# A change to a kernel

A Trainium2 kernel in raw Bass for eight cores. Each change is traced through the code before it is run; then its result is given, and at the end why.

## The inputs

From the reference program:

~~~python
D_MODEL = 2048
BATCH = 1
SEQ = 16384
DEPTH = 1
HEAD_DIM = 128
HEADS_PER_GROUP = 8
DILATION_GROUPS = ((128, 1), (512, 4), (2048, 16))
N_GROUPS = len(DILATION_GROUPS)
N_QKV_HEADS = N_GROUPS * HEADS_PER_GROUP
ATTN_QKV_WIDTH = N_QKV_HEADS * HEAD_DIM
ATTN_OUT_WIDTH = HEADS_PER_GROUP * HEAD_DIM
ROT_DIM = HEAD_DIM // 4
ROPE_THETA = 500000.0
CONV_WIDTH = D_MODEL
CONV_K = 3
EPS = 1e-6
SPLIT_SIZES = (ATTN_QKV_WIDTH, ATTN_QKV_WIDTH, ATTN_QKV_WIDTH, ATTN_OUT_WIDTH,
               CONV_WIDTH, CONV_WIDTH, CONV_WIDTH, CONV_WIDTH,
               D_MODEL, D_MODEL)
PROJ_WIDTH = sum(SPLIT_SIZES)
SPLIT_POINTS = tuple(int(s) for s in np.cumsum(SPLIT_SIZES)[:-1])
NEG_INF = -1e30
kernel_name = "hybrid_dilated_attn_shortconv_gated_merge"
def setup_inputs(seed: int = 0) -> dict:
    key = jax.random.key(seed)
    ks = jax.random.split(key, 13)
    f32 = jnp.float32
    x = jax.random.normal(ks[0], (BATCH, SEQ, D_MODEL), f32)
    c = jax.random.normal(ks[1], (BATCH, D_MODEL), f32)
    offset = jax.random.randint(ks[2], (BATCH, 1), 0, 1024, dtype=jnp.int32)
    positions = (jnp.arange(SEQ, dtype=jnp.int32)[None, :] + offset).astype(jnp.int32)
    g_pre = 1.0 + 0.05 * jax.random.normal(ks[3], (DEPTH, D_MODEL), f32)
    w_ada = 0.5 * D_MODEL ** -0.5 * jax.random.normal(ks[4], (DEPTH, D_MODEL, 3 * D_MODEL), f32)
    b_ada = 0.02 * jax.random.normal(ks[5], (DEPTH, 3 * D_MODEL), f32)
    w_in = D_MODEL ** -0.5 * jax.random.normal(ks[6], (DEPTH, D_MODEL, PROJ_WIDTH), f32)
    conv_w = CONV_K ** -0.5 * jax.random.normal(ks[7], (DEPTH, CONV_K, CONV_WIDTH), f32)
    w_attn_o = ATTN_OUT_WIDTH ** -0.5 * jax.random.normal(ks[8], (DEPTH, ATTN_OUT_WIDTH, D_MODEL), f32)
    w_conv_o = CONV_WIDTH ** -0.5 * jax.random.normal(ks[9], (DEPTH, CONV_WIDTH, D_MODEL), f32)
    w_o = D_MODEL ** -0.5 * jax.random.normal(ks[10], (DEPTH, D_MODEL, D_MODEL), f32)
    g_post = 1.0 + 0.05 * jax.random.normal(ks[11], (DEPTH, D_MODEL), f32)
    return {"x": x, "c": c, "positions": positions, "g_pre": g_pre, "w_ada": w_ada,
            "b_ada": b_ada, "w_in": w_in, "conv_w": conv_w, "w_attn_o": w_attn_o,
            "w_conv_o": w_conv_o, "w_o": w_o, "g_post": g_post}
~~~

## The kernel

This version passes the check below. Parts that the changes do not touch are left out, as marked.

~~~python
from contextlib import ExitStack
import numpy as np
import concourse.bass as bass
import concourse.mybir as mybir
from concourse.bass_utils import run_bass_kernel_spmd
F32 = mybir.dt.float32
BF16 = mybir.dt.bfloat16
I32 = mybir.dt.int32
U8 = mybir.dt.uint8
AF = mybir.ActivationFunctionType
ALU = mybir.AluOpType
AX = mybir.AxisListType.X
ESZ = {F32: 4, BF16: 2, I32: 4, U8: 1}
NCORES = 8
D = 2048
SEQ = 16384
TOK = SEQ // NCORES
HALO = 2048
KC = D // 128
EPS = 1e-6
CELL = 256
KB = 1024
SBUF_BYTES = 207 * KB
CF_GPRE = 0
CF_BADA = 16
CF_C = 48
CF_CONVW = 64
CF_INVF = 112
CF_ONE = 113
CF_HV = 114
CF_EPS = 115
NCF = 116
GEN = (0, 1, 2, 3)
HIB = (4, 5, 6, 7)
ALLB = (0, 1, 2, 3, 4, 5, 6, 7)
SBK = (4, 5)
PTB = 6
OBK = 7
GROUPS = (1, 0, 2)
HG = (128, 512, 2048)
B_Q, B_K, B_V, B_Z, B_CV, B_GA, B_GC, B_CO, B_WO = 0, 24, 48, 72, 80, 144, 160, 176, 192
NBLK = 208
ALLQ = 96
SCALE = float(128 ** -0.5)
def weight_units():
    us = []
    for base in (B_K, B_V):
        us += [[base + 16 + 4 * a + j for j in range(4)] for a in range(2)]
    for g in GROUPS:
        for base in (B_V, B_K, B_Q):
            us += [[base + 8 * g + 4 * a + j for j in range(4)] for a in range(2)]
    for hf in range(2):
        for c in range(16):
            us.append([B_CV + 4 * c + j for j in range(4)])
            if c in (13, 14):
                us.append([B_Z + 4 * (c - 13) + j for j in range(4)])
        for f in range(16):
            us.append([("ao", f), B_GA + f, B_CO + f, B_GC + f])
    for n in range(4):
        us.append([B_WO + 4 * n + j for j in range(4)])
    return us
UNITS = weight_units()
NU = len(UNITS)
def unit_slot(u):
    if u < 4:
        return (0, 4, 8, 16)[u]
    if u >= NU - 2:
        return 8 + 4 * (u - (NU - 2))
    return 4 * (u % 2)
# ... lines 70 to 84 left out
    def put(self, k, **kw):
        self.items.append(dict(k=k, **kw))
    def use(self, pool):
        if isinstance(pool, int):
            b = pool
        else:
            i = self.rr.get(pool, 0)
            self.rr[pool] = (i + 1) % len(pool)
            b = pool[i]
        self.n_use += 1
        prev, self.bank_use[b] = self.bank_use[b], self.n_use
        return b, self.n_use, prev
    def ring(self, name, size):
        n = self.ring_n.get(name, 0)
        self.ring_n[name] = n + 1
        return n % size, n, (n - size if n >= size else None)
    def at(self, n, fn):
        self.events.setdefault(n, []).append(fn)
    def sub_tick(self):
        for fn in self.events.pop(self.tick_n, ()):
            fn()
        self.tick_n += 1
    def next_unit(self, first):
        u = self.u
        self.u += 1
        assert UNITS[u][0] == first, (u, UNITS[u], first)
        return u
    def weights(self, u, j):
        self.put("w", u=u, j=j)
    def used(self, u, j, last):
        self.block_used[u, j] = last
        if u in (2, 3):
            return
        nxt = u + 4 if u < 2 else u + 2
        if nxt < NU - 2:
            self.weights(nxt, j)
    def att_tick(self):
        for x in self.later:
            x[0] -= 1
        while self.later and self.later[0][0] <= 0:
            self.later.pop(0)[1]()
        i, m = divmod(self.apos, 3)
        if m == 0:
            if i < len(self.quads):
                ui, b = self.quads[i]
                self.put("scores", i=i, ui=ui, b=b, ps=[self.use(SBK[0]), self.use(SBK[1])])
            elif i < ALLQ:
                return
        elif m == 1:
            if 0 <= i - 2 < ALLQ:
                ui, b = self.quads[i - 2]
                self.put("av", i=i - 2, ui=ui, b=b, ps=self.use(OBK))
            if i < ALLQ:
                ui, b = self.quads[i]
                if ui % 8 < 7 and b == 1:
                    self.put("att_load", ui=ui + 1)
        elif 0 <= i - 1 < ALLQ:
            self.put("turn", i=i - 1, ps=self.use(PTB))
            if i < ALLQ:
                ui, b = self.quads[i]
                if ui % 8 < 7 and b == 2:
                    self.put("att_perm", ui=ui + 1)
        if i <= ALLQ + 1:
            self.apos += 1
def group_of(ui):
    return GROUPS[ui // 8], ui % 8
def x_buf(k):
    if k >= 16 or k % 4 < 2:
        return k % 2
    return k % 4 if k < 4 else 2 + k % 4
def x_before(k):
    return next((n for n in range(k - 1, -1, -1) if x_buf(n) == x_buf(k)), None)
def cond_part(n):
    if n < 16:
        return (n,), 2048, 2048
    h, m = divmod(n - 16, 8)
    return (2 * m, 2 * m + 1), 1024 * h, 1024
def make_order():
    o = Order()
    o.put("x", n=0)
    o.put("x", n=1)
# ... lines 166 to 195 left out
    ps = o.use(7)
    o.put("tr", T=0, p=7, ps=ps)
    o.put("ev", T=0, p=7, ps=ps)
    def prep(T, p):
        ps = o.use(HIB)
        o.put("tr", T=T, p=p, ps=ps)
        o.put("ev", T=T, p=p, ps=ps)
    def norm(k):
        o.put("norm", n=k)
        for k2 in range(k + 1, 32):
            if x_before(k2) == k:
                o.put("x", n=k2)
# ... lines 208 to 213 left out
        o.at(n0, lambda T=T: o.put("pos_h", T=T))
        o.at(n1, lambda T=T: o.put("tab_h", T=T))
# ... lines 216 to 220 left out
    for T, keys in ((0, True), (1, True), (0, False), (1, False), (2, True), (2, False), (3, True), (3, False)):
# ... lines 222 to 232 left out
        else:
            for ch in range(2):
                for s in range(4):
# ... lines 236 to 240 left out
                    o.sub_tick()
    def gate(i):
        if i == 0:
            o.put("gate_first")
            o.put("gate_load", kc=0)
        elif i < KC:
            o.put("gate_load", kc=i)
            o.put("gate_mul", kc=i - 1)
        elif i == KC:
            o.put("gate_mul", kc=KC - 1)
            o.put("gate_bias")
        elif i < KC + 5:
            o.put("gate_row", n=i - KC - 1, ps=o.use(HIB))
        else:
            o.put("gate_store")
    for i in range(KC + 6):
        o.at(94 + 2 * i, lambda i=i: gate(i))
    def own_tick():
        o.sub_tick()
        o.att_tick()
    def enqueue(gi):
        for h in range(8):
            for b in range(4):
                o.quads.append((8 * gi + h, b))
    for gi, g in enumerate(GROUPS):
        hn = (128, 512, 0)[g]
        for ch in range(2):
# ... lines 268 to 309 left out
    def conv(hf, c):
        u = o.next_unit(B_CV + 4 * c)
        zt, o.side = o.side, []
        def zstep():
            if zt:
                o.put("a_turn", ps=o.use(HIB), **zt.pop(0))
        halves = 3 if hf == 0 else 2
        for j in range(2):
            for x in range(halves):
                ps = o.use(GEN)
                o.put("feat", what="cc" if j == 0 else "cx", hf=hf, c=c, x=x, u=u, j=j, ps=ps, n=342 if hf == 0 else 512)
                if j == 0:
                    zstep()
                if hf == 1 or x != 1:
                    o.att_tick()
# ... lines 325 to 331 left out
                    zstep()
                o.att_tick()
            o.used(u, j, ps[1])
    def zunit(hf, ch):
        u = o.next_unit(B_Z + 4 * ch)
        late = []
        for s in range(2):
            o.put("o_load", hf=hf, ch=ch, s=s)
        for s in range(8):
            if s + 2 < 8:
                o.put("o_load", hf=hf, ch=ch, s=s + 2)
            T, s4 = divmod(8 * hf + s, 4)
            ps = o.use(GEN)
            o.put("tokm", what="z", T=4 + T, s=s4, u=u, ps=ps, hf=hf, ch=ch, zs=s)
            if len(late) >= 3:
                o.put("a_turn", ps=o.use(HIB), **late.pop(0))
            late.append(dict(hf=hf, ch=ch, s=s))
            o.att_tick()
        for j in range(4):
            o.used(u, j, ps[1])
        o.side += late
# ... lines 353 to 370 left out
    for hf in range(2):
# ... lines 372 to 404 left out
    def __init__(self, e, sem, sems, notes):
        self.e, self.sem, self.sems, self.notes = e, sem, sems, notes
        self.n = 0
        self.seen = {}
    def wait_ge(self, sem, value):
        if value > self.seen.get(sem, 0):
            self.seen[sem] = value
            self.e.wait_ge(self.sems[sem], value)
    def tick(self, *names):
        self.n += 1
        for name in names:
            self.notes[name] = (self.sem, self.n)
        return self.sems[self.sem], 1
    def own(self):
        return self.sem, self.n
class Transfers(Queue):
    def __init__(self, e, sems, notes, landed):
        Queue.__init__(self, e, None, sems, notes)
        self.landed = landed
    def land(self, sem, *names):
        self.landed[sem] = self.landed.get(sem, 0) + 16
        for name in names:
            self.notes[name] = (sem, self.landed[sem])
        return self.sems[sem], 16
class FirstPass(dict):
    def __missing__(self, name):
        return None, 0
def build(at):
    nc = bass.Bass("TRN2", target_bir_lowering=False)
    xin = nc.dram_tensor("xin", [HALO + TOK, D], F32, kind="ExternalInput").ap()
    pos_d = nc.dram_tensor("pos32", [128, HALO + TOK], I32, kind="ExternalInput").ap()
    cf_d = nc.dram_tensor("cstf", [128, NCF], F32, kind="ExternalInput").ap()
    id_d = nc.dram_tensor("ident", [128, 128], F32, kind="ExternalInput").ap()
    mk_d = nc.dram_tensor("masks", [128, 1024], F32, kind="ExternalInput").ap()
    bg_d = nc.dram_tensor("bgate", [1, D], F32, kind="ExternalInput").ap()
    gp_d = nc.dram_tensor("gpost", [128, D], F32, kind="ExternalInput").ap()
    wada_d = nc.dram_tensor("wada", [KC, 128, 3 * D], F32, kind="ExternalInput").ap()
    w_d = nc.dram_tensor("wblk", [NBLK, 128, KC * 128], F32, kind="ExternalInput").ap()
    wao_d = nc.dram_tensor("wao", [16, 128, 8 * 128], F32, kind="ExternalInput").ap()
    out_d = nc.dram_tensor("out", [TOK, D], F32, kind="ExternalOutput").ap()
    q_d = [nc.dram_tensor("qs%d" % g, [1024, TOK], BF16).ap() for g in range(3)]
    k_d = [nc.dram_tensor("ks%d" % g, [1024, TOK], BF16).ap() for g in range(3)]
    kh_d = [nc.dram_tensor("kh%d" % g, [1024, HG[g]], BF16).ap() for g in range(3)]
    v_d = [nc.dram_tensor("vs%d" % g, [TOK, 1024], BF16).ap() for g in range(3)]
    vh_d = [nc.dram_tensor("vh%d" % g, [HG[g], 1024], BF16).ap() for g in range(3)]
    o_d = [nc.dram_tensor("os%d" % g, [TOK, 1024], F32).ap() for g in range(3)]
    md_d = [nc.dram_tensor("md%d" % g, [TOK, 16], F32).ap() for g in range(3)]
    gg_d = nc.dram_tensor("ggs", [128, D], F32).ap()
    o = make_order()
    ORDER = o.items
    notes = {}
    landed = {}
    with ExitStack() as st:
        arena = st.enter_context(nc.sbuf_tensor("arena", [128, SBUF_BYTES], U8))
        PS = [st.enter_context(nc.psum_tensor("pb%d" % i, [128, 512], F32))[0:128, :] for i in range(8)]
        PSB = [p.bitcast(BF16) for p in PS]
        sems = {}
        def sem(name):
            sems[name] = st.enter_context(nc.semaphore("s_" + name))
        for name in ("pe_done", "act_done", "dve_done"):
            sem(name)
        for name in ("cf", "ident", "mask", "gpost", "bgate", "gg_out", "gg_in", "kh", "md_out", "md_in"):
            sem(name)
        for name, n in (("xt", 6), ("wada", 6), ("gw", 2), ("pos_h", 2), ("pos_o", 4), ("w", 20), ("kst1", 6), ("kst2", 3), ("kst3", 3), ("vst", 3),
                        ("qk", 2), ("v", 2), ("ost", 2), ("o_in", 3), ("res", 2), ("y", 6)):
            for i in range(n):
                sem("%s%d" % (name, i))
        def sb(lo, shape, dtype, parts=128):
            n = int(np.prod(shape)) * ESZ[dtype]
            assert lo + n <= SBUF_BYTES
            ap = arena[0:parts, lo:lo + n]
            if dtype != U8:
                ap = ap.bitcast(dtype)
            if len(shape) == 2:
                ap = ap.rearrange("p (a b) -> p a b", a=shape[0])
            elif len(shape) == 3:
                ap = ap.rearrange("p (a b c) -> p a b c", a=shape[0], b=shape[1])
            return ap
        class Region:
            def __init__(self, lo, end):
                self.p, self.end = lo, end
            def buf(self, shape, dtype, parts=128):
                lo = (self.p + CELL - 1) // CELL * CELL
                self.p = lo + int(np.prod(shape)) * ESZ[dtype]
                assert self.p <= self.end, "region overflow by %d" % (self.p - self.end)
                return sb(lo, shape, dtype, parts)
        rs = Region(0, 5 * KB)
        cf = rs.buf([NCF], F32)
        identB = rs.buf([128], BF16)
# ... lines 494 to 500 left out
        E0 = HT0 + 16 * KB
# ... lines 502 to 504 left out
        MI0 = GC0 + 32 * KB
        HX = sb(E0, [KC, 1026], BF16)
        O0, O3 = sb(HT0, [KC, 512], BF16), sb(O3B, [KC, 512], BF16)
        H3b = sb(GC0 + 16 * KB, [KC, 512], BF16)
        H = [O0, HX[:, :, 514:1026], O0, H3b, HX[:, :, 2:514], HX[:, :, 514:1026], O0, O3]
# ... lines 510 to 533 left out
        ost = [ra.buf([4, 128], F32) for _ in range(2)]
# ... lines 535 to 550 left out
        aT_lo = CV0 - 16 * KB
# ... lines 552 to 557 left out
        sg = [sb(CV0 + 2 * KB * i, [512], F32) for i in range(4)]
        gcT = sb(GC0, [KC, 1024], BF16)
        mT = [sb(MI0, [KC, 1024], BF16), sb(E0, [KC, 1024], BF16)]
        def mix_bufs(lo, end):
            r = Region(lo, end)
            return dict(o=[[r.buf([512], F32) for _ in range(3)] for _ in range(3)], sz=[r.buf([512], F32) for _ in range(3)],
                        a=[r.buf([512], BF16) for _ in range(4)], md=r.buf([3, 8, 16], F32), w=r.buf([3, 8, 8], F32), m=r.buf([8, 8], F32),
                        e=r.buf([3, 8, 8], F32))
        CB = [mix_bufs(MI0, aT_lo), mix_bufs(E0, E0 + 32 * KB)]
        ry = Region(MI0 + 32 * KB, SBUF_BYTES)
        yb = [sb(x, [D], F32) for x in (HT0, HT0 + 8 * KB, O3B, O3B + 8 * KB)] + [ry.buf([D], F32) for _ in range(2)]
        xo = [ry.buf([D], F32) for _ in range(2)]
        gg = ry.buf([D], F32)
        ssp = ry.buf([16, 4], F32)
        sst = [ry.buf([4], F32) for _ in range(2)]
        junk = ry.buf([512], BF16)
        def perm(g, T, dst):
            if g == 0:
                return dst[:, 512 * T:512 * T + 512], (lambda ap: ap)
            if g == 1:
                return dst[:, 512 * T:512 * T + 512].rearrange("p (r j) -> p r j", r=4), (lambda ap: ap.rearrange("p (j r) -> p r j", r=4))
            return (dst.rearrange("p (r i) -> p r i", r=16)[:, :, 32 * T:32 * T + 32], lambda ap: ap.rearrange("p (i r) -> p r i", r=16))
        def near_perm(g, dst):
            if g == 1:
                return dst.rearrange("p (r j) -> p r j", r=4), (lambda ap: ap.rearrange("p (j r) -> p r j", r=4))
            return dst[:, 0:HG[g]], (lambda ap: ap)
        def prev_of(g, t):
            if g == 0:
                return ("H", 0) if t == 0 else ("O", t - 1)
            if g == 1:
                return ("H", t) if t < 4 else ("O", t - 4)
            return ("H", t)
        def kv_views(ui, g, t):
            B = ua[ui % 2]
            kH = B["kH"] if g == 2 else khs[ui % 2]
            vH = B["vH"] if g == 2 else vhs[ui % 2]
            w, pt = prev_of(g, t)
            kp = (kH if w == "H" else B["kO"])[:, 128 * pt:128 * pt + 128]
            vp = (vH if w == "H" else B["vO"])[:, pt, :]
            return kp, vp, B["kO"][:, 128 * t:128 * t + 128], B["vO"][:, t, :], w == "H"
        def o_before(hf, ch, s):
            if s >= 3:
                return hf, ch, s - 3
            return (hf, 0, (6, 7, 5)[s]) if ch == 1 else None
        def tensor_program(e):
            q = Queue(e, "pe_done", sems, notes)
            def bank(ps):
                if ps[2] is not None:
                    q.wait_ge(*at["free", ps[2]])
                return PS[ps[0]]
            def tile_ready(T):
                q.wait_ge(*at["ev", T, 6])
                q.wait_ge(*at["ev", T, 7])
            for it in ORDER:
                k = it["k"]
                if k == "mod_sum":
# ... lines 614 to 616 left out
                    if h:
                        q.wait_ge(*at["free", "mod %d" % (h - 1)])
                    for i in ((range(16, 32), range(8), range(8, 16))[h]):
                        ins = e.matmul(PS[7][:, i:i + 1], lhsT=acc[:, 128 * i:128 * i + 128], rhs=cf[:, CF_ONE:CF_ONE + 1], start=True, stop=True)
                    ins.then_inc(*q.tick(("mod_sum", h)))
                elif k == "tr":
                    T, p, ps = it["T"], it["p"], it["ps"]
# ... lines 624 to 632 left out
                elif k == "feat":
# ... lines 634 to 666 left out
                    for kc in range(nk):
                        if what == "halo_k" and it["T"] == 0:
                            q.wait_ge(*at["ev", 0, kc // 2])
                        ins = e.matmul(pv, lhsT=wb[:, kc, :], rhs=rhs[:, kc, :], start=(kc == 0), stop=(kc == nk - 1))
                    ins.then_inc(*q.tick(*names))
                elif k == "tokm":
                    what, u, ps = it["what"], it["u"], it["ps"]
# ... lines 674 to 681 left out
                        if what == "halo_v" and s == 3:
                            names.append(("halo_v", it["T"], it["ch"]))
                    pv = bank(ps)
                    for kc in range(KC):
                        q.wait_ge(*at["w", u, kc // 4])
                        ins = e.matmul(pv, lhsT=lhs[:, kc, 128 * s:128 * s + 128], rhs=slotT[unit_slot(u) + kc // 4][:, kc % 4, :],
                                       start=(kc == 0), stop=(kc == KC - 1))
                    ins.then_inc(*q.tick(*names))
                elif k == "scores":
                    i, ui, b = it["i"], it["ui"], it["b"]
                    g, h = group_of(ui)
                    q.wait_ge(*at["qk", ui])
                    if g == 2:
                        q.wait_ge(*at["perm", ui])
                    for t4 in range(4):
# ... lines 697 to 705 left out
                        if t4 % 2 == 1:
                            ins.then_inc(*q.tick(("grp", ps[1]), ("scores", i)))
                elif k == "turn":
                    i, ps = it["i"], it["ps"]
# ... lines 710 to 716 left out
                elif k == "av":
# ... lines 718 to 722 left out
                    for t4 in range(4):
                        _, vp, _, vc, _ = kv_views(ui, g, 4 * b + t4)
                        for x, vv in enumerate((vp, vc)):
                            c0 = (t4 * 2 + x) * 128
                            ins = e.matmul(pv[:, 128 * t4:128 * t4 + 128], lhsT=ptb[i % 2][:, c0:c0 + 128], rhs=vv, start=(x == 0), stop=(x == 1))
                    ins.then_inc(*q.tick(("grp", ps[1]), ("av", i)))
                elif k == "gate_row":
                    n, ps = it["n"], it["ps"]
# ... lines 731 to 734 left out
                elif k == "a_turn":
                    hf, ch, s, ps = it["hf"], it["ch"], it["s"], it["ps"]
                    bank(ps)
                    q.wait_ge(*at["a", hf, ch, s])
                    for x in range(4):
                        ins = e.transpose(out=PSB[ps[0]][:, 128 * x:128 * x + 128], in_=CB[hf]["a"][s % 4][:, 128 * x:128 * x + 128], identity=identB)
                    ins.then_inc(*q.tick(("grp", ps[1]), ("a_turn", hf, ch, s)))
        def scalar_program(e):
            q = Queue(e, "act_done", sems, notes)
            def full(ps):
                q.wait_ge(*at["grp", ps[1]])
                return PS[ps[0]]
            for it in ORDER:
                k = it["k"]
                if k == "norm":
# ... lines 750 to 756 left out
                    elif T == 1:
                        q.wait_ge(*at["norm", kk - 4])
                    e.activation(out=xh_, in_=x_, func=AF.Square, accum_out=s_[:, 0:1]).then_inc(*q.tick())
                    q.wait_ge(*at["cf"])
                    q.wait_ge(*q.own())
                    e.activation(out=s_[:, 2:3], in_=s_[:, 0:1], func=AF.Sqrt, scale=1.0 / D, bias=cf[:, CF_EPS:CF_EPS + 1]).then_inc(*q.tick(("rms", kk)))
                elif k in ("tab_h", "tab_o"):
                    T = it["T"]
# ... lines 765 to 781 left out
                elif k == "feat":
# ... lines 783 to 807 left out
                    elif what == "cc":
# ... lines 809 to 819 left out
                        dst = ccf[:, 342 * x:342 * x + 342] if hf == 0 else ccs[x]
                        e.copy(out=dst, in_=pv[:, 0:n]).then_inc(*q.tick(("free", ps[1]), ("cc", hf, c, x)))
                    elif what == "zc":
                        hf, c, x = it["hf"], it["c"], it["x"]
                        pv = full(ps)
                        q.wait_ge(*at["cx", hf, c, 2 if hf == 0 else 1])
                        e.activation(out=ccs[x], in_=pv, func=AF.Silu).then_inc(*q.tick(("free", ps[1]), ("zc", hf, c, x)))
                    elif what in ("ga", "gc"):
                        hf, f, x = it["hf"], it["f"], it["x"]
# ... lines 829 to 831 left out
                        else:
                            q.wait_ge(*at["merged", hf, f - 1, x])
                        e.activation(out=sg[x if what == "ga" else 2 + x], in_=pv, func=AF.Sigmoid).then_inc(*q.tick(("free", ps[1]), (what + "_sig", hf, f, x)))
                elif k == "tokm":
                    what, ps = it["what"], it["ps"]
                    pv = full(ps)
                    if what in ("halo_v", "near_v", "own_v"):
                        if it["st"][2] is not None:
                            q.wait_ge(*at["stored", "vst", it["st"][2]])
                        e.copy(out=vst[it["st"][0]], in_=pv).then_inc(*q.tick(("free", ps[1]), ("staged", "vst", it["st"][1])))
                    elif what == "z":
                        hf, ch, s = it["hf"], it["ch"], it["zs"]
                        if o_before(hf, ch, s):
                            q.wait_ge(*at[("a",) + o_before(hf, ch, s)])
                        e.activation(out=CB[hf]["sz"][s % 3], in_=pv, func=AF.Silu).then_inc(*q.tick(("free", ps[1]), ("z_silu", hf, ch, s)))
                    else:
                        t, n = it["t"], it["n"]
                        if t >= 6:
                            q.wait_ge(*at["out", t - 6])
                        elif n == 0:
                            q.wait_ge(*at["md", 2])
                        e.copy(out=yb[t % 6][:, 512 * n:512 * n + 512], in_=pv).then_inc(*q.tick())
                        if t or n:
                            q.wait_ge(*squared)
                        e.activation(out=junk, in_=pv, func=AF.Square, accum_out=ssp[:, t, n:n + 1]).then_inc(*q.tick(("free", ps[1]), ("sq", t, n)))
                        squared = q.own()
                elif k == "scores":
                    i, ui, b = it["i"], it["ui"], it["b"]
# ... lines 860 to 863 left out
                    else:
                        q.wait_ge(*at["gg"])
                    for t4 in range(4):
                        e.activation(out=prb[(i % 2) * 4 + t4], in_=smb[t4 // 2][:, (t4 % 2) * 256:(t4 % 2) * 256 + 256], func=AF.Exp, scale=SCALE,
                                     bias=negm[i % 2][:, t4:t4 + 1], accum_out=md_sb[g][:, 4 * b + t4, h, 1:2]).then_inc(*q.tick(("exp", i, t4)))
                elif k == "av":
                    i, ps = it["i"], it["ps"]
                    pv = full(ps)
                    if i >= 2:
                        q.wait_ge(*at["ost", i - 2])
                    e.copy(out=ost[i % 2], in_=pv.rearrange("p (t d) -> p t d", t=4)).then_inc(*q.tick(("free", ps[1]), ("o", i)))
                elif k == "att_perm" and group_of(it["ui"])[0] == 2:
                    ui = it["ui"]
# ... lines 877 to 897 left out
        def vector_program(e):
            q = Queue(e, "dve_done", sems, notes)
            def full(ps):
                q.wait_ge(*at["grp", ps[1]])
                return PS[ps[0]]
            def tt(out, a, b, op, *names):
                e.tensor_tensor(out=out, in0=a, in1=b, op=op).then_inc(*q.tick(*names))
# ... lines 905 to 922 left out
            for it in ORDER:
# ... lines 924 to 956 left out
                elif k in ("tab_h", "tab_o"):
                    T = it["T"]
# ... lines 959 to 961 left out
                    MAGIC = 12582912.0
                    C1 = 6.28125
                    C2 = float(np.float32(2.0 * np.pi - 6.28125))
                    PI_LO = 3.1415925
# ... lines 966 to 999 left out
                elif k == "feat":
                    what, ps = it["what"], it["ps"]
                    if what == "halo_k" and it["pair"]:
                        T = it["T"]
# ... lines 1004 to 1077 left out
                    elif what == "gc":
# ... lines 1079 to 1084 left out
                        if f == 0:
                            q.wait_ge(*at["a_turn", hf, 1, 7])
                        tt(mT[hf][:, f, 512 * x:512 * x + 512], sg[x], sg[2 + x], ALU.add, ("merged", hf, f, x))
                elif k == "taps":
                    hf, c = it["hf"], it["c"]
                    cw = CF_CONVW + 3 * c
                    q.wait_ge(*q.own())
                    e.tensor_scalar(out=ubuf, in0=pbuf[:, 2:1026], scalar1=cf[:, cw + 2:cw + 3], scalar2=None, op0=ALU.mult).then_inc(*q.tick())
                    for x in (1, 0):
                        q.wait_ge(*q.own())
                        e.scalar_tensor_tensor(out=ubuf, in0=pbuf[:, x:x + 1024], scalar=cf[:, cw + x:cw + x + 1], in1=ubuf,
                                               op0=ALU.mult, op1=ALU.add).then_inc(*q.tick(("taps", hf, c)))
                    pbuf_read = q.own()
                elif k == "tokm" and it["what"] == "z":
                    hf, ch, s = it["hf"], it["ch"], it["zs"]
                    C = CB[hf]
                    ob = C["o"][s % 3]
                    q.wait_ge(*at["o_in", hf, ch, s])
                    q.wait_ge(*at["mixed", hf])
                    for g in range(3):
# ... lines 1105 to 1109 left out
                        tt(ob[0], ob[0], ob[g], ALU.add)
                    q.wait_ge(*q.own())
                    q.wait_ge(*at["z_silu", hf, ch, s])
                    if ch or s >= 4:
                        q.wait_ge(*at["a_turn", hf, ch if s >= 4 else 0, (s - 4) % 8])
                    tt(C["a"][s % 4], ob[0], C["sz"][s % 3], ALU.mult, ("a", hf, ch, s))
                elif k == "mix":
                    hf = it["hf"]
                    C = CB[hf]
# ... lines 1119 to 1121 left out
                    M = C["m"]
# ... lines 1123 to 1162 left out
                elif k == "turn":
                    i, ps = it["i"], it["ps"]
                    full(ps)
                    if i >= 2:
                        q.wait_ge(*at["av", i - 2])
                    e.tensor_copy(out=ptb[i % 2], in_=PSB[ps[0]]).then_inc(*q.tick(("free", ps[1]), ("turned", i)))
                elif k == "gate_mul":
                    kc = it["kc"]
                    q.wait_ge(*at["gw", kc])
                    if kc == 0:
                        q.wait_ge(*at["tr", 6, 7])
                        e.tensor_scalar(out=gacc, in0=gw[0], scalar1=cf[:, CF_C:CF_C + 1], scalar2=None, op0=ALU.mult).then_inc(*q.tick(("gate_mul", kc)))
                    else:
                        q.wait_ge(*q.own())
                        e.scalar_tensor_tensor(out=gacc, in0=gw[kc % 2], scalar=cf[:, CF_C + kc:CF_C + kc + 1], in1=gacc, op0=ALU.mult, op1=ALU.add).then_inc(*q.tick(("gate_mul", kc)))
                elif k == "gate_bias":
                    q.wait_ge(*q.own())
# ... lines 1180 to 1186 left out
                elif k == "fin":
                    t = it["t"]
                    sb_, y = sst[t % 2], yb[t % 6]
                    q.wait_ge(*at["sq", t, 3])
                    e.reduce_sum(out=sb_[:, 0:1], in_=ssp[:, t, :], axis=AX).then_inc(*q.tick(("sum_sq", t)))
                    q.wait_ge(*at["out_rms", t])
                    e.reciprocal(out=sb_[:, 2:3], in_=sb_[:, 1:2]).then_inc(*q.tick())
                    q.wait_ge(*at["gg_in"])
                    q.wait_ge(*q.own())
                    e.scalar_tensor_tensor(out=y, in0=y, scalar=sb_[:, 2:3], in1=gg, op0=ALU.mult, op1=ALU.mult).then_inc(*q.tick())
                    q.wait_ge(*at["res", t])
                    q.wait_ge(*q.own())
                    tt(y, y, xo[t % 2], ALU.add, ("fin", t))
        def gpsimd_program(e):
            q = Transfers(e, sems, notes, landed)
            e.dma_start(out=identB, in_=id_d).then_inc(*q.land("ident", ("ident")))
            e.dma_start(out=msk, in_=mk_d).then_inc(*q.land("mask", ("mask")))
            for it in ORDER:
                k = it["k"]
                if k == "pos_h":
                    T = it["T"]
                    if T >= 2:
                        q.wait_ge(*at["rope_h", T - 2])
                    e.dma_start(out=tabH[T % 2][1], in_=pos_d[:, 512 * T:512 * T + 512]).then_inc(*q.land("pos_h%d" % (T % 2), ("pos", "tab_h", T)))
                elif k == "pos_o":
                    T = it["T"]
                    q.wait_ge(*at["halo_v", 3, 0])
                    e.dma_start(out=sinO[:, 512 * T:512 * T + 512], in_=pos_d[:, HALO + 512 * T:HALO + 512 * T + 512]).then_inc(*q.land("pos_o%d" % T, ("pos", "tab_o", T)))
                elif k == "w":
                    u, j = it["u"], it["j"]
                    s = unit_slot(u) + j
                    if u < 4:
                        q.wait_ge(*at["wada", 30])
                        if u == 3:
                            q.wait_ge(*at["cond", 28 if j == 0 else 29])
                    elif u < 6:
                        q.wait_ge(*at["grp", o.block_used[u - 4, j]])
                    elif u < NU - 2:
                        q.wait_ge(*at["grp", o.block_used[u - 2, j]])
                    else:
                        q.wait_ge(*at["yc", 1, 15, 1])
                    b = UNITS[u][j]
                    if isinstance(b, tuple):
                        e.dma_start(out=slotF[s][:, 0:8, :], in_=wao_d[b[1]].rearrange("p (a b) -> p a b", a=8)).then_inc(*q.land("w%d" % s, ("w", u, j)))
                    else:
                        e.dma_start(out=slotF[s], in_=w_d[b].rearrange("p (a b) -> p a b", a=KC)).then_inc(*q.land("w%d" % s, ("w", u, j)))
        def sync_program(e):
            q = Transfers(e, sems, notes, landed)
            e.dma_start(out=cf, in_=cf_d).then_inc(*q.land("cf", ("cf")))
            for it in ORDER:
# ... lines 1237 to 1356 left out
                elif k == "gate_store":
                    q.wait_ge(*at["gate", 3])
                    e.dma_start(out=gg_d, in_=gpb).then_inc(*q.land("gg_out", ("gg")))
                elif k == "mix":
                    hf = it["hf"]
                    if hf == 0:
                        q.wait_ge(*at["av", 95])
                        q.wait_ge(*at["ost", 94])
                        q.wait_ge(*at["ost", 95])
                    else:
                        q.wait_ge(*at["gc", 0, 15, 1])
                    q.wait_ge(*at["md", 2])
                    for g in range(3):
                        e.dma_start(out=CB[hf]["md"][:, g, :, :], in_=md_d[g].rearrange("(n p) c -> p n c", p=128)[:, 8 * hf:8 * hf + 8, :]).then_inc(
                            *q.land("md_in", ("md_in", hf)))
                elif k == "o_load":
                    hf, ch, s = it["hf"], it["ch"], it["s"]
                    n = 8 * hf + s
                    if o_before(hf, ch, s):
                        q.wait_ge(*at[("a",) + o_before(hf, ch, s)])
                    for g in range(3):
                        e.dma_start(out=CB[hf]["o"][s % 3][g], in_=o_d[g][128 * n:128 * n + 128, 512 * ch:512 * ch + 512]).then_inc(
                            *q.land("o_in%d" % (s % 3), ("o_in", hf, ch, s)))
                elif k == "gg_load":
                    q.wait_ge(*at["merged", 1, 15, 1])
                    e.dma_start(out=gg, in_=gg_d).then_inc(*q.land("gg_in", ("gg_in")))
                elif k == "res":
                    t = it["t"]
                    r = HALO + 128 * t
                    if t >= 2:
                        q.wait_ge(*at["fin", t - 2])
                    e.dma_start(out=xo[t % 2], in_=xin[r:r + 128, :]).then_inc(*q.land("res%d" % (t % 2), ("res", t)))
                elif k == "fin":
                    t = it["t"]
                    q.wait_ge(*at["fin", t])
                    e.dma_start(out=out_d[128 * t:128 * t + 128, :], in_=yb[t % 6]).then_inc(*q.land("y%d" % (t % 6), ("out", t)))
            for t in range(10, 16):
                q.wait_ge(*at["out", t])
        with nc.Block() as block:
# ... lines 1396 to 1401 left out
def build_program():
    return build(build(FirstPass())[1])[0]
def _fblocks(w, kc):
    K, N = w.shape
    nb = N // 128
    a = w.reshape(kc, 128, nb, 128)
    return np.ascontiguousarray(a.transpose(2, 1, 0, 3)).reshape(nb, 128, kc * 128)
def _tblocks(w):
    K, N = w.shape
    a = w.reshape(4, 4, 128, N // 512, 512)
    return np.ascontiguousarray(a.transpose(3, 0, 2, 1, 4)).reshape(N // 512 * 4, 128, 2048)
_PROG = {}
def kernel(x, c, positions, g_pre, w_ada, b_ada, w_in, conv_w, w_attn_o, w_conv_o, w_o, g_post):
# ... lines 1415 to 1444 left out
    def colT(v, n):
        return np.asarray(v, f32).reshape(n, 128).T
# ... lines 1447 to 1450 left out
    NEG = f32(-1e30)
# ... lines 1452 to 1455 left out
    for core in range(NCORES):
# ... lines 1457 to 1471 left out
        cstf[:, CF_INVF] = np.tile(inv_freq, 8)
# ... lines 1473 to 1484 left out
    res = run_bass_kernel_spmd(_PROG["nc"], in_maps, core_ids=list(range(NCORES)))
# ... lines 1486 to 1488 left out
~~~

## The check

Each version is built for the chip and then run in the instruction-level simulator with its race detector on. The run must end, and the outputs must be finite and agree with the reference within bounds. A version can fail by a data race, a semaphore race, a deadlock, NaN or inf, wrong values, a read of memory that it has not written, or a refusal by the build. The simulator fills memory that was never written with NaN and refuses most reads of bytes that still belong to an earlier tile.

## Change 1, to the kernel above

~~~diff
--- before.py
+++ after.py
@@ -61,6 +61,8 @@
     return us
 UNITS = weight_units()
 NU = len(UNITS)
+O_RING = (5, 3)
+A_RING = (6, 4)
 def unit_slot(u):
     if u < 4:
         return (0, 4, 8, 16)[u]
@@ -159,6 +161,9 @@
         return (n,), 2048, 2048
     h, m = divmod(n - 16, 8)
     return (2 * m, 2 * m + 1), 1024 * h, 1024
+def fin_parts(t):
+    n = 4 if t == TOK // 128 - 1 else 1
+    return [(D // n * i, D // n * i + D // n) for i in range(n)]
 def make_order():
     o = Order()
     o.put("x", n=0)
@@ -254,7 +259,7 @@
         else:
             o.put("gate_store")
     for i in range(KC + 6):
-        o.at(94 + 2 * i, lambda i=i: gate(i))
+        o.at(94 + 2 * i + (4 if i > KC else 0), lambda i=i: gate(i))
     def own_tick():
         o.sub_tick()
         o.att_tick()
@@ -318,7 +323,7 @@
             for x in range(halves):
                 ps = o.use(GEN)
                 o.put("feat", what="cc" if j == 0 else "cx", hf=hf, c=c, x=x, u=u, j=j, ps=ps, n=342 if hf == 0 else 512)
-                if j == 0:
+                if j == 1:
                     zstep()
                 if hf == 1 or x != 1:
                     o.att_tick()
@@ -332,18 +337,20 @@
                     zstep()
                 o.att_tick()
             o.used(u, j, ps[1])
+        assert not zt
     def zunit(hf, ch):
         u = o.next_unit(B_Z + 4 * ch)
         late = []
-        for s in range(2):
+        ahead = O_RING[hf] - 1
+        for s in range(ahead):
             o.put("o_load", hf=hf, ch=ch, s=s)
         for s in range(8):
-            if s + 2 < 8:
-                o.put("o_load", hf=hf, ch=ch, s=s + 2)
+            if s + ahead < 8:
+                o.put("o_load", hf=hf, ch=ch, s=s + ahead)
             T, s4 = divmod(8 * hf + s, 4)
             ps = o.use(GEN)
             o.put("tokm", what="z", T=4 + T, s=s4, u=u, ps=ps, hf=hf, ch=ch, zs=s)
-            if len(late) >= 3:
+            if len(late) >= A_RING[hf] - 1 - (hf == 0):
                 o.put("a_turn", ps=o.use(HIB), **late.pop(0))
             late.append(dict(hf=hf, ch=ch, s=s))
             o.att_tick()
@@ -466,7 +473,7 @@
         for name in ("cf", "ident", "mask", "gpost", "bgate", "gg_out", "gg_in", "kh", "md_out", "md_in"):
             sem(name)
         for name, n in (("xt", 6), ("wada", 6), ("gw", 2), ("pos_h", 2), ("pos_o", 4), ("w", 20), ("kst1", 6), ("kst2", 3), ("kst3", 3), ("vst", 3),
-                        ("qk", 2), ("v", 2), ("ost", 2), ("o_in", 3), ("res", 2), ("y", 6)):
+                        ("qk", 2), ("v", 2), ("ost", 2), ("o_in", 5), ("res", 2), ("y", 6)):
             for i in range(n):
                 sem("%s%d" % (name, i))
         def sb(lo, shape, dtype, parts=128):
@@ -558,12 +565,12 @@
         sg = [sb(CV0 + 2 * KB * i, [512], F32) for i in range(4)]
         gcT = sb(GC0, [KC, 1024], BF16)
         mT = [sb(MI0, [KC, 1024], BF16), sb(E0, [KC, 1024], BF16)]
-        def mix_bufs(lo, end):
+        def mix_bufs(hf, lo, end):
             r = Region(lo, end)
-            return dict(o=[[r.buf([512], F32) for _ in range(3)] for _ in range(3)], sz=[r.buf([512], F32) for _ in range(3)],
-                        a=[r.buf([512], BF16) for _ in range(4)], md=r.buf([3, 8, 16], F32), w=r.buf([3, 8, 8], F32), m=r.buf([8, 8], F32),
+            return dict(o=[[r.buf([512], F32) for _ in range(3)] for _ in range(O_RING[hf])], sz=[r.buf([512], F32) for _ in range(3)],
+                        a=[r.buf([512], BF16) for _ in range(A_RING[hf])], md=r.buf([3, 8, 16], F32), w=r.buf([3, 8, 8], F32), m=r.buf([8, 8], F32),
                         e=r.buf([3, 8, 8], F32))
-        CB = [mix_bufs(MI0, aT_lo), mix_bufs(E0, E0 + 32 * KB)]
+        CB = [mix_bufs(0, MI0, aT_lo), mix_bufs(1, E0, E0 + 32 * KB)]
         ry = Region(MI0 + 32 * KB, SBUF_BYTES)
         yb = [sb(x, [D], F32) for x in (HT0, HT0 + 8 * KB, O3B, O3B + 8 * KB)] + [ry.buf([D], F32) for _ in range(2)]
         xo = [ry.buf([D], F32) for _ in range(2)]
@@ -595,10 +602,9 @@
             kp = (kH if w == "H" else B["kO"])[:, 128 * pt:128 * pt + 128]
             vp = (vH if w == "H" else B["vO"])[:, pt, :]
             return kp, vp, B["kO"][:, 128 * t:128 * t + 128], B["vO"][:, t, :], w == "H"
-        def o_before(hf, ch, s):
-            if s >= 3:
-                return hf, ch, s - 3
-            return (hf, 0, (6, 7, 5)[s]) if ch == 1 else None
+        def a_step(hf, ch, s, ring):
+            n = 8 * ch + s - ring
+            return (hf, n // 8, n % 8) if n >= 0 else None
         def tensor_program(e):
             q = Queue(e, "pe_done", sems, notes)
             def bank(ps):
@@ -737,7 +743,7 @@
                     bank(ps)
                     q.wait_ge(*at["a", hf, ch, s])
                     for x in range(4):
-                        ins = e.transpose(out=PSB[ps[0]][:, 128 * x:128 * x + 128], in_=CB[hf]["a"][s % 4][:, 128 * x:128 * x + 128], identity=identB)
+                        ins = e.transpose(out=PSB[ps[0]][:, 128 * x:128 * x + 128], in_=CB[hf]["a"][(8 * ch + s) % A_RING[hf]][:, 128 * x:128 * x + 128], identity=identB)
                     ins.then_inc(*q.tick(("grp", ps[1]), ("a_turn", hf, ch, s)))
         def scalar_program(e):
             q = Queue(e, "act_done", sems, notes)
@@ -841,19 +847,16 @@
                         e.copy(out=vst[it["st"][0]], in_=pv).then_inc(*q.tick(("free", ps[1]), ("staged", "vst", it["st"][1])))
                     elif what == "z":
                         hf, ch, s = it["hf"], it["ch"], it["zs"]
-                        if o_before(hf, ch, s):
-                            q.wait_ge(*at[("a",) + o_before(hf, ch, s)])
-                        e.activation(out=CB[hf]["sz"][s % 3], in_=pv, func=AF.Silu).then_inc(*q.tick(("free", ps[1]), ("z_silu", hf, ch, s)))
+                        if a_step(hf, ch, s, 3):
+                            q.wait_ge(*at[("a",) + a_step(hf, ch, s, 3)])
+                        e.activation(out=CB[hf]["sz"][(8 * ch + s) % 3], in_=pv, func=AF.Silu).then_inc(*q.tick(("free", ps[1]), ("z_silu", hf, ch, s)))
                     else:
                         t, n = it["t"], it["n"]
-                        if t >= 6:
-                            q.wait_ge(*at["out", t - 6])
-                        elif n == 0:
+                        if t == 0 and n == 0:
                             q.wait_ge(*at["md", 2])
-                        e.copy(out=yb[t % 6][:, 512 * n:512 * n + 512], in_=pv).then_inc(*q.tick())
                         if t or n:
                             q.wait_ge(*squared)
-                        e.activation(out=junk, in_=pv, func=AF.Square, accum_out=ssp[:, t, n:n + 1]).then_inc(*q.tick(("free", ps[1]), ("sq", t, n)))
+                        e.activation(out=junk, in_=pv, func=AF.Square, accum_out=ssp[:, t, n:n + 1]).then_inc(*q.tick(("sq", t, n)))
                         squared = q.own()
                 elif k == "scores":
                     i, ui, b = it["i"], it["ui"], it["b"]
@@ -1095,10 +1098,22 @@
                         e.scalar_tensor_tensor(out=ubuf, in0=pbuf[:, x:x + 1024], scalar=cf[:, cw + x:cw + x + 1], in1=ubuf,
                                                op0=ALU.mult, op1=ALU.add).then_inc(*q.tick(("taps", hf, c)))
                     pbuf_read = q.own()
+                elif k == "tokm" and it["what"] == "out":
+                    t, n, ps = it["t"], it["n"], it["ps"]
+                    q.wait_ge(*at["gg_in"])
+                    if t >= 6:
+                        q.wait_ge(*at["out", t - 6])
+                    elif n == 0:
+                        q.wait_ge(*at["md", 2])
+                    q.wait_ge(*at["sq", t, n])
+                    if n == 3:
+                        e.reduce_sum(out=sst[t % 2][:, 0:1], in_=ssp[:, t, :], axis=AX).then_inc(*q.tick(("sum_sq", t)))
+                    tt(yb[t % 6][:, 512 * n:512 * n + 512], PS[ps[0]], gg[:, 512 * n:512 * n + 512], ALU.mult, ("free", ps[1]))
                 elif k == "tokm" and it["what"] == "z":
                     hf, ch, s = it["hf"], it["ch"], it["zs"]
                     C = CB[hf]
-                    ob = C["o"][s % 3]
+                    n = 8 * ch + s
+                    ob = C["o"][n % O_RING[hf]]
                     q.wait_ge(*at["o_in", hf, ch, s])
                     q.wait_ge(*at["mixed", hf])
                     for g in range(3):
@@ -1110,9 +1125,9 @@
                         tt(ob[0], ob[0], ob[g], ALU.add)
                     q.wait_ge(*q.own())
                     q.wait_ge(*at["z_silu", hf, ch, s])
-                    if ch or s >= 4:
-                        q.wait_ge(*at["a_turn", hf, ch if s >= 4 else 0, (s - 4) % 8])
-                    tt(C["a"][s % 4], ob[0], C["sz"][s % 3], ALU.mult, ("a", hf, ch, s))
+                    if a_step(hf, ch, s, A_RING[hf]):
+                        q.wait_ge(*at[("a_turn",) + a_step(hf, ch, s, A_RING[hf])])
+                    tt(C["a"][n % A_RING[hf]], ob[0], C["sz"][n % 3], ALU.mult, ("a", hf, ch, s))
                 elif k == "mix":
                     hf = it["hf"]
                     C = CB[hf]
@@ -1187,16 +1202,13 @@
                 elif k == "fin":
                     t = it["t"]
                     sb_, y = sst[t % 2], yb[t % 6]
-                    q.wait_ge(*at["sq", t, 3])
-                    e.reduce_sum(out=sb_[:, 0:1], in_=ssp[:, t, :], axis=AX).then_inc(*q.tick(("sum_sq", t)))
                     q.wait_ge(*at["out_rms", t])
                     e.reciprocal(out=sb_[:, 2:3], in_=sb_[:, 1:2]).then_inc(*q.tick())
-                    q.wait_ge(*at["gg_in"])
-                    q.wait_ge(*q.own())
-                    e.scalar_tensor_tensor(out=y, in0=y, scalar=sb_[:, 2:3], in1=gg, op0=ALU.mult, op1=ALU.mult).then_inc(*q.tick())
                     q.wait_ge(*at["res", t])
                     q.wait_ge(*q.own())
-                    tt(y, y, xo[t % 2], ALU.add, ("fin", t))
+                    for x, (c0, c1) in enumerate(fin_parts(t)):
+                        e.scalar_tensor_tensor(out=y[:, c0:c1], in0=y[:, c0:c1], scalar=sb_[:, 2:3], in1=xo[t % 2][:, c0:c1],
+                                               op0=ALU.mult, op1=ALU.add).then_inc(*q.tick(("fin", t, x), ("fin", t)))
         def gpsimd_program(e):
             q = Transfers(e, sems, notes, landed)
             e.dma_start(out=identB, in_=id_d).then_inc(*q.land("ident", ("ident")))
@@ -1371,12 +1383,12 @@
                             *q.land("md_in", ("md_in", hf)))
                 elif k == "o_load":
                     hf, ch, s = it["hf"], it["ch"], it["s"]
-                    n = 8 * hf + s
-                    if o_before(hf, ch, s):
-                        q.wait_ge(*at[("a",) + o_before(hf, ch, s)])
+                    n, i = 8 * hf + s, (8 * ch + s) % O_RING[hf]
+                    if a_step(hf, ch, s, O_RING[hf]):
+                        q.wait_ge(*at[("a",) + a_step(hf, ch, s, O_RING[hf])])
                     for g in range(3):
-                        e.dma_start(out=CB[hf]["o"][s % 3][g], in_=o_d[g][128 * n:128 * n + 128, 512 * ch:512 * ch + 512]).then_inc(
-                            *q.land("o_in%d" % (s % 3), ("o_in", hf, ch, s)))
+                        e.dma_start(out=CB[hf]["o"][i][g], in_=o_d[g][128 * n:128 * n + 128, 512 * ch:512 * ch + 512]).then_inc(
+                            *q.land("o_in%d" % i, ("o_in", hf, ch, s)))
                 elif k == "gg_load":
                     q.wait_ge(*at["merged", 1, 15, 1])
                     e.dma_start(out=gg, in_=gg_d).then_inc(*q.land("gg_in", ("gg_in")))
@@ -1388,8 +1400,9 @@
                     e.dma_start(out=xo[t % 2], in_=xin[r:r + 128, :]).then_inc(*q.land("res%d" % (t % 2), ("res", t)))
                 elif k == "fin":
                     t = it["t"]
-                    q.wait_ge(*at["fin", t])
-                    e.dma_start(out=out_d[128 * t:128 * t + 128, :], in_=yb[t % 6]).then_inc(*q.land("y%d" % (t % 6), ("out", t)))
+                    for x, (c0, c1) in enumerate(fin_parts(t)):
+                        q.wait_ge(*at["fin", t, x])
+                        e.dma_start(out=out_d[128 * t:128 * t + 128, c0:c1], in_=yb[t % 6][:, c0:c1]).then_inc(*q.land("y%d" % (t % 6), ("out", t)))
             for t in range(10, 16):
                 q.wait_ge(*at["out", t])
         with nc.Block() as block:
~~~

### Trace

1. Hunks in order:
   - `O_RING=(5,3)` and `A_RING=(6,4)` set ring depths.
   - `fin_parts` splits tile 15 into four 512-column parts.
   - Gate events with i > 16 move four ticks later.
   - `zstep` moves from j==0 to j==1, and `assert not zt` is added.
   - `zunit` gets deeper `o_load` prefetch and a later `a_turn`.
   - `o_in` semaphores go from 3 to 5.
   - `mix_bufs` grows for hf 0.
   - `a_step` replaces `o_before` in ACT and sync, and DVE uses it too.
   - The copy into `yb` moves from ACT to a DVE multiply by `gg`, and `free` moves with it.
   - `fin` becomes one fused op per part, with one store per part.

2. Gate events. The old ticks were 126 (i=16), 128, ..., 136 (i=21). The new ones are 126, 132, ..., 140. Does the tick counter still reach 140, and does ACT's wait on `at["gg"]` in `scores` still come after the gate rows? The halo loop has eight passes; the V passes give 2 x 4 `sub_tick`s each. The first own group adds `own_tick`s before quads are enqueued, in partly unseen lines. Own V, K and Q for one group are 32 steps each, so the order goes well past 140 if each step ticks. The order i=16 (`gate_bias`), 17..20 (rows), 21 (store) is kept. Nothing printed contradicts it.

3. The hf 0 `o` ring: `ahead` = 4. Loads n=0..3 go first, then n=s+4 at step s. Load n=5 (s=1) waits `a_step(0,0,5,5)` = ("a",0,0,0). Load n=7 waits a 2. In ch 1, n=8 uses slot 3 and waits a 3, while n=15 uses slot 0 and waits a 10. DVE uses `C["o"][n % O_RING[hf]]`, the same index. Each `a` product comes after all three weighted reads of that slot, on DVE's counted semaphore. The load that reuses a slot therefore follows its last read. Sync reaches load s+4 needing only a s-1, so no cycle forms.

4. `o_in` counts: each load adds 3 x 16 = 48 to its slot's semaphore. A slot's next load waits on an `a` that itself waited for the full previous count, so increments of two loads cannot mix. For hf 1 the ring is 3, `ahead` = 2, and semaphores 0..2 continue from hf 0's totals. The hf 1 `mix` waits `gc 0,15,1`, after hf 0's products, so the carry-over is ordered. The Trainium skill's DMA page warns about two in-flight DMAs sharing a semaphore; here only the full total of the slot is waited for.

5. The `sz` ring stays 3, indexed (8ch+s)%3. ACT at n waits a n-3: n=8 (slot 2) waits a 5 (slot 2), which agrees. DVE reads `n % 3`.

6. The `a` ring: hf 0 has slots n%6. In `zunit` the pop threshold is 6-1-1 = 4. So `a_turn` 0 is put after z 4, `a_turn` 3 after z 7, and 4..7 go to `side`. DVE's a 6 waits `a_turn` 0, which PE issues after z 4. a 8 and a 9 wait turns 2 and 3. a 10 waits turn 4, drained in the next `conv`, before the second `zunit`. For hf 1 the threshold is 3; a 4 waits turn 0, put after z 3. PE's turn 0 waits only a 0 and its bank. No cycle.

7. Does `assert not zt` hold? Leftovers are 4 for hf 0 and 3 for hf 1. The j==1 loop gives 3 and 2 steps, plus the second `zstep` site, in partly unseen lines. Four are reached if that site runs at least once, three likewise. UNITS places a conv after each z unit (13, z, 14, z, 15), so `side` is always picked up.

8. Space: the hf 0 dict in bytes is o 5*3*2048 = 30720, sz 6144, a 6*1024 = 6144, md 1536, w 768, m 256, e 768, in all 46336 (before: 32000). Its bound is `aT_lo`, whose relation to MI0 is unseen, so the total cannot be formed. hf 1 stays at 32000 of 32768.

9. The grown area: what lived there before? Sync's `mix` waits `av 95` and both `ost` stores before the o loads, and DVE's `a` writes follow `o_in`. The ACT write of `sz` is different: it now lands at MI0+30720 rather than MI0+18432, and its own branch waits only for its PE group and, from n=3, a n-3. PE order covers attention buffers read by that engine. The printed `z` branch alone does not show that a buffer still read by a DMA (`ost`, `md_sb`) in that range is covered. The placement lines are left out, so this remains a risk rather than a finding. On the later side, `mT[0]` (32 KiB from MI0) overlays o and part of sz. Its first write waits `a_turn hf,1,7`, the last turn, which follows every `a` product.

10. The output stage. ACT squares PSUM into `junk` and ticks ("sq",t,n). DVE waits that tick, then runs `tt(yb, PS, gg, mult)` and ticks `free`. ACT and DVE reads of one bank are thus serial, and PE refills only after `free`. One PSUM input and one SBUF input are legal on VectorE, as the PSUM page of the Trainium skill allows at most one tensor from PSUM. DVE skips `grp`, but sq comes after ACT's `full(ps)`.

11. Who covers the old ACT waits on `yb`? DVE takes `out t-6` for t >= 6 and `md 2` at n==0 otherwise. Earlier PE reads of HT0 and O3B precede this tile's group, hence sq. ACT keeps `md 2` once, before its first `junk`/`ssp` write. `gg_in` is waited before the first multiply; sync's `gg_load` waits only `merged 1,15,1`, on DVE before the output.

12. `reduce_sum` at n==3 follows sq t,3; ACT counts in order, so all four `ssp` columns are written. Could it overwrite `sst[t%2][0]` while ACT still reads tile t-2? DVE's fin t-2 waited `out_rms t-2`. With `fin` put after its own tile, that precedes tile t's `reduce_sum`. ACT's root waits `sum_sq t`, which DVE reaches without waiting for it: no deadlock.

13. `fin`: after reciprocal, `q.own()` covers the four y products and the scalar. The value is (pv*gg)*rstd + xo, the old formula reassociated. Parts for t=15 are 0:512, ..., 1536:2048; ("fin",t) ends at the last part, and each store waits its own tick. Semaphore y3 gets 16 (t=3), 16 (t=9), then 64; the last wait is for 96. DVE waited out 9 before tile 15, so phases do not mix.

14. Does DVE's new branch fire? It needs `what == "out"`; the order's put is unseen, while ACT treats it as the remaining case. The name fits.

15. Weighing: ring indices, counts, bank hand-off and the final parts all close. The riskiest new access is DVE's read of `PS[ps[0]]` behind ACT's square, closed by `q.wait_ge(*at["sq", t, n])`. What stays open is the enlarged hf 0 region: its fit before `aT_lo`, and the moved `sz` against late attention stores. The forecast is a pass.

Verdict before the run: it passes the check (chance of passing: 77 in 100).

### Result

The version passed the check. It also gave the right result on a Trainium2 chip.

## Why change 1 passed

A near version failed with a data race:

~~~text
PsumBankConflict: PSUM bank conflict (core 0): DVE READ(pb0) and the earlier Activation READ(pb0) both use PSUM bank 0, partitions 0-31, and nothing orders them: the earlier instruction is Activation instruction #1289 and engine DVE is only synchronized with Activation instructions through #1288.
Prior Instruction I-23403 : ACT Activation out=[dt.bfloat16@arena_set+105216:[[105984, 128], [1, 512]], dt.float32@arena_set+52416:[[52992, 128], [1, 1]]] in=[dt.float32@pb0_set:[[512, 128], [1, 512]], 0, 1, 0] func=ActivationFunctionType.Square  update:S[s_act_done]++1
[cut]
~~~

From that version to this one (the hunks that bear on the fault; 4 others are left out):

~~~diff
--- before.py
+++ after.py
@@ -1106,5 +1101,4 @@
                 elif k == "tokm" and it["what"] == "out":
                     t, n, ps = it["t"], it["n"], it["ps"]
-                    pv = full(ps)
                     q.wait_ge(*at["gg_in"])
                     if t >= 6:
@@ -1112,5 +1106,8 @@
                     elif n == 0:
                         q.wait_ge(*at["md", 2])
-                    tt(yb[t % 6][:, 512 * n:512 * n + 512], pv, gg[:, 512 * n:512 * n + 512], ALU.mult, ("scaled", ps[1]))
+                    q.wait_ge(*at["sq", t, n])
+                    if n == 3:
+                        e.reduce_sum(out=sst[t % 2][:, 0:1], in_=ssp[:, t, :], axis=AX).then_inc(*q.tick(("sum_sq", t)))
+                    tt(yb[t % 6][:, 512 * n:512 * n + 512], PS[ps[0]], gg[:, 512 * n:512 * n + 512], ALU.mult, ("free", ps[1]))
                 elif k == "tokm" and it["what"] == "z":
                     hf, ch, s = it["hf"], it["ch"], it["zs"]
~~~

The easiest place to break is the output stage, where two engines now read one PSUM bank. ACT squares the matmul result with `e.activation(out=junk, in_=pv, func=AF.Square, ...)`, and DVE multiplies the same bank by `gg`. The line that separates them is `q.wait_ge(*at["sq", t, n])` on DVE, because ("sq",t,n) is ticked by that very ACT instruction. DVE's multiply then ticks `("free", ps[1])`, so PE refills the bank only after both reads.

The near version shows what the wait prevents. There DVE took `pv = full(ps)`, which waits only for PE's `grp`. Nothing there made it wait for ACT's square of the same bank. Its message names DVE READ(pb0) against Activation READ(pb0), gives the ACT instruction as #1289 with func Square, and says DVE was synchronized only through #1288, one increment short. Its multiply ticked `scaled` where this version ticks `free`; a tick after the multiply cannot order the multiply behind ACT's read.

The deciding rule comes from the message and from the Trainium skill's PSUM page, which agree: two different engines may not use one bank and quadrant at once, reads against reads included. By that page the chip raises an error and colliding reads mostly return wrong data; no chip run of the near version is shown. This version also gave the right result on a chip.

The trace in hindsight. Step 10 decided it: it put ACT's square and DVE's multiply on one bank and closed the pair with the `sq` wait, the line the near version lacks. The recounts hold: 46336 bytes for hf 0, `a_turn` thresholds 4 and 3, and 96 as the last value on y3. Steps 2, 7, 8, 9, 12 and 14 leaned partly on left-out lines. The result settles step 7's assert, step 8's fit before `aT_lo` and, for the simulated order, step 9's doubt about `sz` landing on late attention stores. Step 14's branch is confirmed by the near version's DVE read of pb0.

To carry over. When a second engine starts reading a PSUM bank directly, check that it is ordered behind the first reader as well as behind the matmul (here the one `sq` wait gives both), and that the bank is freed only after the last reader; two reads collide too.
